# A change to a kernel

A Trainium2 kernel in Tile. Each change is traced through the code before it is run; then its result is given, and at the end why.

## The inputs

From the reference program:

~~~python
D_MODEL = 1024
BATCH = 1
SEQ = 4096
DEPTH = 1
CHUNK = 64
Q_BLOCK = 128
D_MIX = D_MODEL
W_ATTN = D_MIX // 2
W_RWKV = D_MIX - W_ATTN
ATTN_HEAD_DIM = 64
ATTN_HEADS = W_ATTN // (2 * ATTN_HEAD_DIM)
RWKV_HEAD_DIM = 64
RWKV_HEADS = W_RWKV // RWKV_HEAD_DIM
DECAY_LORA = max(32, int(round(1.8 * D_MODEL ** 0.5 / 32)) * 32)
AAA_LORA = max(32, int(round(1.8 * D_MODEL ** 0.5 / 32)) * 32)
RMS_EPS = 1e-6
SUBLN_EPS = 1e-5
GN_EPS = 1e-5 * RWKV_HEAD_DIM
SPLITS = (W_ATTN, W_ATTN, W_ATTN, W_ATTN,
          W_RWKV, W_RWKV, W_RWKV, DECAY_LORA, AAA_LORA, W_RWKV)
D_IN = sum(SPLITS)
SHIFT_WIDTH = 3 * W_RWKV + DECAY_LORA + AAA_LORA
kernel_name = "hymba_diffattn_rwkv7_chunk_causal"
_first_inputs = setup_inputs
_narrow_inputs = setup_inputs
~~~

The reference program's inputs, by name, type and shape:

~~~text
x: float32 [1, 4096, 1024]
norm_g: float32 [1, 1024]
w_in: float32 [1, 1024, 4224]
lambda_q1: float32 [1, 64]
lambda_k1: float32 [1, 64]
lambda_q2: float32 [1, 64]
lambda_k2: float32 [1, 64]
subln_g: float32 [1, 128]
shift_mu: float32 [1, 1664]
w0: float32 [1, 512]
w2: float32 [1, 64, 512]
a0: float32 [1, 512]
a2: float32 [1, 64, 512]
k_k: float32 [1, 512]
k_a: float32 [1, 512]
r_k: float32 [1, 8, 64]
ln_x_g: float32 [1, 512]
ln_x_b: float32 [1, 512]
w_out: float32 [1, 1024, 1024]
final_g: float32 [1024]
~~~

## The kernel

This version passes the check below. Parts that the changes do not touch are left out, as marked.

~~~python
import math
from contextlib import ExitStack
import concourse.bass as bass
import concourse.tile as tile
from concourse import mybir
from concourse.masks import make_identity
from concourse._compat import with_exitstack
F32 = mybir.dt.float32
F32R = mybir.dt.float32r
I32 = mybir.dt.int32
AF = mybir.ActivationFunctionType
ALU = mybir.AluOpType
AX = mybir.AxisListType
PSUM = bass.MemoryType.PSUM
DRAM = bass.MemoryType.DRAM
C_Q, C_K, C_V, C_GA, C_R, C_KB, C_VB, C_WA, C_GB = 0, 512, 1024, 1536, 2048, 2560, 3072, 3584, 3712
LAM_INIT = 0.8 - 0.6 * math.exp(-0.3 * 0)
NEG_HALF_E = -0.5 * math.exp(-0.5)
RMS_EPS = 1e-6
SUBLN_EPS = 1e-5
# ... lines 21 to 32 stand in the diff
def rr(ap):
    return ap.bitcast(F32R)
@with_exitstack
def hymba_kernel(
    ctx: ExitStack,
    tc: tile.TileContext,
    x, norm_g, w_in, lambda_q1, lambda_k1, lambda_q2, lambda_k2, subln_g, shift_mu,
    w0, w2, a0, a2, k_k, k_a, r_k, ln_x_g, ln_x_b, w_out, final_g,
    out,
    phases=(1, 2, 3),
    scratch=None,
):
    nc = tc.nc
    S, D = x.shape[1], x.shape[2]
    KD = D // 128
    NB = S // BT
    NU = S // 256
    x, out = x[0], out[0]
    w_in, w_out = w_in[0], w_out[0]
    cst = ctx.enter_context(tc.tile_pool(name="cst", bufs=1))
    dram = ctx.enter_context(tc.tile_pool(name="dram", bufs=1, space=DRAM))
    def scr(name, shape, dt=F32):
        if scratch is not None and name in scratch:
# ... lines 56 to 59 left out
    v_d = scr("v_d", [S, 512])
    ga_d = scr("ga_d", [S, 512])
    rb_d = scr("rb_d", [4, 128, S])
    kb_d = scr("kb_d", [4, 128, S])
    wa_d = scr("wa_d", [128, S])
    vb_d = scr("vb_d", [S + 1, 512])
    gb_d = scr("gb_d", [S, 512])
    mix_d = scr("mix_d", [S, D])
    ws_d = scr("ws_d", [17, 4, 128, 1024])
# ... lines 69 to 74 left out
    def rsqrt(dst, src, scale, eps):
        n = src.shape[-1]
        nc.gpsimd.tensor_scalar(dst, src, scale, eps, ALU.mult, ALU.add)
        nc.gpsimd.tensor_tensor(dst, dst, mhalf[: src.shape[0], :n], ALU.pow)
# ... lines 79 to 88 left out
def _phase1(ctx, tc, nc, e):
    x, w_in, norm_g, shift_mu = e["x"], e["w_in"], e["norm_g"], e["shift_mu"]
    S, D, KD, NB, NU = e["S"], e["D"], e["KD"], e["NB"], e["NU"]
    ident, rsqrt = e["ident"], e["rsqrt"]
    q_d, k_d, v_d, ga_d = e["q_d"], e["k_d"], e["v_d"], e["ga_d"]
    rb_d, kb_d, wa_d, vb_d, gb_d, mix_d = e["rb_d"], e["kb_d"], e["wa_d"], e["vb_d"], e["gb_d"], e["mix_d"]
    ws_d = e["ws_d"]
    NT = BT // 256
    rp = ctx.enter_context(tc.tile_pool(name="rp", bufs=1))
    rt2 = ctx.enter_context(tc.tile_pool(name="rt2", bufs=W["tb1"]))
    sml = ctx.enter_context(tc.tile_pool(name="sml", bufs=2))
    c1 = ctx.enter_context(tc.tile_pool(name="c1", bufs=1))
    xp = ctx.enter_context(tc.tile_pool(name="xp", bufs=1))
    xtp = ctx.enter_context(tc.tile_pool(name="xtp", bufs=1))
    wsp = ctx.enter_context(tc.tile_pool(name="wsp", bufs=W["wb"]))
    pop = ctx.enter_context(tc.tile_pool(name="pop", bufs=1))
    stg = ctx.enter_context(tc.tile_pool(name="stg", bufs=W["sb"]))
    ps_g = ctx.enter_context(tc.tile_pool(name="ps_g", bufs=3, space=PSUM))
    ps_c = ctx.enter_context(tc.tile_pool(name="ps_c", bufs=1, space=PSUM))
    ps_y = ctx.enter_context(tc.tile_pool(name="ps_y", bufs=1, space=PSUM))
    ps_j = ctx.enter_context(tc.tile_pool(name="ps_j", bufs=W["pj"], space=PSUM))
    def pair_cols(dst, src):
        for hf in range(2):
            nc.sync.dma_start(dst[64 * hf:64 * hf + 64], src[0, 256 * hf:256 * hf + 256].rearrange("(p f) -> f p", p=4))
    def stack_rows(dst, src):
        for hf in range(2):
            lo = 256 * (1 - hf)
            nc.sync.dma_start(dst[64 * hf:64 * hf + 64], src[:, lo:lo + 256].to_broadcast([64, 256]))
    bg = {}
    xh = xtp.tile([128, KD, BT], F32R, name="xh")
    xl = xtp.tile([128, KD, BT], F32R, name="xl")
    assert NT == 2
    xraw = {}
    def x_load(b, t):
# ... lines 123 to 129 stand in the diff
    def x_norm(b, t, junk=None):
        for xv in xraw[b, t]:
            ss = sml.tile([128, 2], F32, tag="ss", name="ss")
            for hf in range(2):
                jk = ps_g.tile([128, 512], F32, tag="pg", name="jk") if junk is None else junk
                nc.scalar.activation(jk, xv[:, 512 * hf:512 * hf + 512], AF.Square, accum_out=ss[:, hf:hf + 1])
            rs = sml.tile([128, 1], F32, tag="rs", name="rs")
            nc.vector.tensor_tensor(rs, ss[:, 0:1], ss[:, 1:2], ALU.add)
            rsqrt(rs, rs, 1.0 / D, RMS_EPS)
            nc.vector.tensor_scalar_mul(xv, xv, rs)
    def x_trans(b, t):
        xs = xraw.pop((b, t))
        ts = slice(256 * t, 256 * t + 256)
        for k2 in range(KD // 2):
            pt = ps_g.tile([128, 2, 256], F32, tag="pg", name="pt")
            for kk in range(2):
                k = 2 * k2 + kk
                for s in range(2):
                    nc.tensor.transpose(pt[:, kk, 128 * s:128 * s + 128], xs[s][:, 128 * k:128 * k + 128], ident)
            for kk in range(2):
                k = 2 * k2 + kk
# ... lines 151 to 240 stand in the diff
            nc.scalar.activation(o, po, AF.Copy, scale=om_f[:, gi:gi + 1])
            mu = mu_f[:, gi:gi + 1]
            nc.vector.scalar_tensor_tensor(o[:, 1:512], in0=po[:, 0:511], scalar=mu, in1=o[:, 1:512], op0=ALU.mult, op1=ALU.add)
            nc.vector.scalar_tensor_tensor(o[:, 0:1], in0=carry[:, gi:gi + 1], scalar=mu, in1=o[:, 0:1], op0=ALU.mult, op1=ALU.add)
            nc.vector.tensor_copy(carry[:, gi:gi + 1], po[:, 511:512])
            nc.sync.dma_start(dst[:, t0:t0 + 512], o)
        return f
    def ev_split(dst, h, t0):
        def f(po):
            a = stg.tile([128, 512], F32R, tag="st", name="sh")
            b = stg.tile([128, 512], F32R, tag="st", name="sl")
            nc.scalar.copy(a, po)
            nc.vector.tensor_tensor(b, po, fr(a), ALU.subtract)
# ... lines 254 to 321 stand in the diff
    HELD = min(NB, W["held"])
# ... lines 323 to 340 stand in the diff
    UN = {}
    cdone, odone, bvd = [0], [0], [0]
    pre = {}
    def tmp(nm):
        return rt2.tile([128, 2, 256], F32, tag="tmp", name=nm)
    def load_rk(u, hp):
        t0 = 256 * u
        p2 = slice(2 * hp, 2 * hp + 2)
        rr_, kr = tmp("rr"), tmp("kr")
        nc.sync.dma_start(rr_, rb_d[p2, :, t0:t0 + 256].rearrange("j p t -> p j t"))
        nc.sync.dma_start(kr, kb_d[p2, :, t0:t0 + 256].rearrange("j p t -> p j t"))
        return rr_, kr
    def p_load(u):
        wa = sml.tile([128, 256], F32, tag="wa", name="wa", bufs=1)
        nc.sync.dma_start(wa, wa_d[:, 256 * u:256 * u + 256])
        pre[u] = (wa, load_rk(u, 0))
    p1done, gsdone = [0], [0]
    PU = {}
    def p1_unit(u):
        while odone[0] < 2 * (u - 2) or cdone[0] < 4 * (u - 1) or gsdone[0] < u:
            yield 1
        ARF = rp.tile([128, 4, 4, 2, 64], F32, tag="ARF", name="ARF", bufs=2)
        WC = sml.tile([128, 4, 4], F32, tag="WC", name="WC", bufs=3)
        BON = sml.tile([128, 4, 4], F32, tag="BON", name="BON", bufs=3)
        RN = sml.tile([128, 4, 4], F32, tag="RN", name="RN", bufs=3)
        rnv = RN.rearrange("p (a b) j -> p a b j", b=2)
        wa, nx = pre.pop(u)
# ... lines 368 to 371 left out
        for i in range(2):
            hi, lo = slice(64 * i, 64 * i + 64), slice(64 - 64 * i, 128 - 64 * i)
            nc.scalar.copy(wah[i][hi], wa[hi])
            nc.vector.tensor_tensor(wah[i][lo], wa[hi], fr(wah[i][hi]), ALU.subtract)
        yield W["a0"]
        for hp in range(2):
            p2 = slice(2 * hp, 2 * hp + 2)
            rv, kr = nx
            pw = ps_g.tile([128, 2, 256], F32, tag="pg", name="pw")
            pa = ps_g.tile([128, 2, 256], F32, tag="pg", name="pa")
            for j in range(2):
                for i, po in enumerate((pw, pa)):
                    nc.tensor.matmul(po[:, j], lrh[i][:, 2 * hp + j], wah[i], start=True, stop=False)
                    nc.tensor.matmul(po[:, j], lrl[i][:, 2 * hp + j], wah[i], start=False, stop=True)
            q2 = tmp("q2")
# ... lines 387 to 389 left out
            lw = tmp("lw")
            tha = tmp("tha")
            for j in range(2):
                nc.scalar.activation(lw[:, j], pw[:, j], AF.Tanh, scale=0.5, bias=w0h[:, 2 * hp + j:2 * hp + j + 1])
            pss = ps_g.tile([128, 2, 2, 2], F32, tag="pg", name="pss")
# ... lines 395 to 411 left out
            f = tmp("f")
# ... lines 413 to 415 left out
            ec = sml.tile([128, 8, 65], F32, tag="ec", name="ec", bufs=1)
# ... lines 417 to 428 left out
            nc.vector.tensor_tensor(arv[:, :, 1], v3(rv), ec[:, :, 1:65], ALU.mult)
            rk = rv
            nc.gpsimd.tensor_tensor(rk, rv, km, ALU.mult)
# ... lines 432 to 435 left out
            for hf in range(2):
                sl = slice(64 * hf, 64 * hf + 64)
                nc.vector.tensor_tensor(bkv[sl, :, 1 - hf], v3(km)[sl], v3(en)[sl], ALU.mult)
# ... lines 439 to 441 left out
            for hf in range(2):
                sl = slice(64 * hf, 64 * hf + 64)
                nc.vector.scalar_tensor_tensor(bkv[sl, :, hf], in0=v3(tha)[sl], scalar=-0.5, in1=v3(en)[sl], op0=ALU.mult, op1=ALU.mult)
            yield W["a8"]
            pbn = ps_g.tile([128, 2, 2, 2], F32, tag="pg", name="pbn")
# ... lines 447 to 451 left out
            yield W["ba"]
            bov = BON.rearrange("p (a b) j -> p a b j", b=2)
            for par in range(2):
                for hf in range(2):
                    nc.scalar.copy(bov[64 * hf:64 * hf + 64, :, par, p2], pbn[64 * par:64 * par + 64, :, :, 1 - hf])
            yield W["a9"]
        PU[u] = (ARF, WC, BON, RN, BKF)
    def p2_unit(u):
        while u not in PU:
            yield 1
        ARF, WC, BON, RN, BKF = PU.pop(u)
# ... lines 463 to 465 left out
        for c in range(4):
            while cdone[0] < 4 * u + c + 1 - W["gb"]:
                yield 1
            GS[c] = rp.tile([128, 4, 2, 128], F32, tag="GS", name="GS", bufs=W["gb"])
            bkt[c] = rp.tile([128, 4, 128], F32, tag="bkt", name="bkt", bufs=W["gb"])
            pgs = [ps_g.tile([128, 4, 128], F32, tag="pg", name="pgg") for _ in range(2)]
            for j in range(4):
                for h in range(2):
                    sl = slice(64 * h, 64 * h + 64)
                    nc.tensor.matmul(
                        pgs[h][:, j], BKF[sl, j, c].rearrange("p s t -> p (s t)"),
                        ARF[sl, j, c].rearrange("p s t -> p (s t)"), start=True, stop=True)
# ... lines 478 to 481 left out
            pbk = ps_g.tile([128, 4, 128], F32, tag="pg", name="pbk")
# ... lines 483 to 485 left out
            nc.scalar.copy(bkt[c], pbk)
            for q in range(4):
                sl = slice(32 * q, 32 * q + 32)
                nc.scalar.copy(DG[sl, 4 * c:4 * c + 4], GS[c][sl, :, q // 2, 32 * (q % 2):32 * (q % 2) + 32])
# ... lines 490 to 495 left out
        nc.gpsimd.iota(TL, pattern=[[1, 32], [-2, 16]], base=0, channel_multiplier=0, allow_small_or_imprecise_dtypes=True)
# ... lines 497 to 512 left out
        pz = ps_g.tile([128, 16, 32], F32, tag="pg", name="pz")
# ... lines 514 to 521 left out
        while cdone[0] < 4 * (u - 1):
            yield
        Zs = rp.tile([128, 16, 32], F32, tag="e2", name="Zs", bufs=3)
        nc.scalar.copy(Zs[32:64], pz[32:64])
        nc.vector.tensor_copy(Zs[96:128], pz[96:128])
        for q in range(4):
            sl = slice(32 * q, 32 * q + 32)
            nc.scalar.copy(TT[sl, :, 32 * (q % 2):32 * (q % 2) + 32], DT[sl])
        for c in range(4):
            for h in range(2):
                sl = slice(64 * h, 64 * h + 64)
                nc.gpsimd.tensor_scalar(GS[c][sl, :, h, 0:64], ARF[sl, :, c, 0], 1.0, 0.0, ALU.mult, ALU.add)
        yield W["b6"]
        pt = ps_g.tile([128, 16, 32], F32, tag="pg", name="ptt")
# ... lines 536 to 542 left out
        nc.scalar.copy(TT[0:32, :, 32:64], pt[0:32])
# ... lines 544 to 547 left out
    def load_v(g):
        t0 = 128 * g
        vs = rp.tile([128, 2, 256], F32, tag="vs", name="vs", bufs=2)
        vp = rp.tile([128, 2, 256], F32, tag="vp", name="vp", bufs=1)
        for hf in range(2):
            cl = slice(256 * (1 - hf), 256 * (1 - hf) + 256)
            sl = slice(64 * hf, 64 * hf + 64)
            nc.sync.dma_start(vs[sl], vb_d[t0 + 1:t0 + 129, cl].rearrange("(c p) d -> p c d", p=64))
            nc.sync.dma_start(vp[sl], vb_d[t0:t0 + 128, cl].rearrange("(c p) d -> p c d", p=64))
        return vs, vp
    def shift_v(vs, vp):
        nc.gpsimd.tensor_tensor(vp, vp, vs, ALU.subtract)
# ... lines 560 to 562 left out
        return rp.tile([128, 4, 4, 64], F32, tag="svu", name="svu", bufs=2)
    def fill_v(svu, vs, c):
        src = vs[:, c].rearrange("p (o n) -> p o n", o=1)
        lo = svu[0:64].rearrange("p (a b) j d -> p a b (j d)", b=2)[:, :, 1]
        hi = svu[64:128].rearrange("p (a b) j d -> p a b (j d)", b=2)[:, :, 0]
        nc.scalar.copy(lo, src[0:64].broadcast_to([64, 2, 256]))
        nc.vector.tensor_copy(hi, src[64:128].broadcast_to([64, 2, 256]))
    posts = []
    def c_stream():
        svu = new_svu()
# ... lines 573 to 575 left out
        py = None
        for ch in range(4 * NU):
            u, c = divmod(ch, 4)
            while u not in UN:
# ... lines 580 to 582 left out
                pl = ps_y.tile([128, 2, 4, 64], F32, tag="py", name="pl").rearrange("p a b c -> p (a b c)")
                nc.tensor.matmul(pl[:, 0:1], orow, lam, start=True, stop=True)
                nc.vector.tensor_copy(e["nlam"], pl[:, 0:1])
            if c % 2 == 0:
                while odone[0] < ch // 2 - 1:
                    yield
                if vnext is not None:
                    vs = vnext
                else:
                    vs, vp = load_v(ch // 2)
                    yield W["c0"]
# ... lines 594 to 600 left out
            if c % 2 == 1 and vnext is not None:
# ... lines 602 to 612 left out
            for j in range(4):
                for h in range(2):
                    sl = slice(64 * h, 64 * h + 64)
                    nc.tensor.matmul(pu[sl, j], TT[sl, 4 * c + j], xs[sl, j], start=True, stop=True)
            if c % 2 == 0:
                py = ps_y.tile([128, 2, 4, 64], F32, tag="py", name="py")
            for j in range(4):
                for h in range(2):
                    sl = slice(64 * h, 64 * h + 64)
                    ot = slice(64 * (1 - h), 64 * (1 - h) + 64)
                    nc.tensor.matmul(py[ot, c % 2, j], ARF[sl, j, c, 1], svu[sl, h, j],
                                     start=(c % 2 == 0 and j == 0), stop=False, skip_group_check=True)
# ... lines 625 to 627 left out
            if vnext is None and ch + 2 < 4 * NU and c % 2 == 0 and bvd[0] >= ch // 2 and done_r[0] * BT >= 64 * (ch + 4):
                vnext, vp = load_v(ch // 2 + 1)
            yield W["c5"]
            for h in range(2):
                sl = slice(64 * h, 64 * h + 64)
                nc.vector.tensor_tensor(svu[sl, 2 + h], pu[sl], RN[sl, c].rearrange("p (j o) -> p j o", o=1).to_broadcast([64, 4, 64]), ALU.mult)
# ... lines 634 to 637 left out
            for j in range(4):
                for h in range(2):
                    sl = slice(64 * h, 64 * h + 64)
                    ot = slice(64 * (1 - h), 64 * (1 - h) + 64)
                    nc.tensor.matmul(py[ot, c % 2, j], GS[c][:, j, h, 64:128], svu[:, 2 + h, j],
                                     start=False, stop=(c % 2 == 1 and j == 3), skip_group_check=True)
                if j == 1:
                    yield W["c7"]
            for h in range(2):
                sl = slice(64 * h, 64 * h + 64)
                nc.vector.tensor_tensor(nsv[sl, h], pst[sl], svu[sl, h], ALU.add)
            for h in range(2):
                sl = slice(64 * h, 64 * h + 64)
                nc.vector.tensor_tensor(nsv[sl, h], nsv[sl, h], WC[sl, :, c:c + 1].to_broadcast([64, 4, 64]), ALU.mult)
            if c % 2 == 1 and vnext is not None:
# ... lines 653 to 655 left out
            if c % 2 == 1:
                posts.append((ch // 2, py, vs, BON))
            cdone[0] += 1
            if c == 3:
                UN.pop(u)
    def g8(a):
        return a.rearrange("p c (j d) -> p (c j) d", d=64)
    def o_stream():
        for g in range(2 * NU):
            while not posts:
                yield
            _, py, vs, BON = posts.pop(0)
            t0, c2 = 128 * g, g % 2
            yv = pop.tile([128, 2, 256], F32, tag="yv", name="yv")
            nc.scalar.copy(yv, py.rearrange("p c j d -> p c (j d)"))
            bon = BON[:, 2 * c2:2 * c2 + 2].rearrange("p c (j o) -> p (c j) o", o=1)
            bv = pop.tile([128, 2, 256], F32, tag="bv", name="bv")
# ... lines 673 to 680 left out
            sq = pop.tile([128, 2, 256], F32, tag="sq", name="sq")
# ... lines 682 to 686 left out
            gb = pop.tile([128, 2, 256], F32, tag="sq", name="gb")
            for hf in range(2):
                cl = slice(256 * (1 - hf), 256 * (1 - hf) + 256)
                nc.sync.dma_start(gb[64 * hf:64 * hf + 64], gb_d[t0:t0 + 128, cl].rearrange("(c p) d -> p c d", p=64))
            yield W["o3"]
            yield W["o4"]
            nc.vector.tensor_tensor(g8(yv), g8(yv), vr.unsqueeze(2).broadcast_to([128, 8, 64]), ALU.mult)
            nc.vector.tensor_tensor(yv, yv, lng.unsqueeze(1).broadcast_to([128, 2, 256]), ALU.mult)
            yield W["o5"]
            nc.vector.tensor_tensor(yv, yv, bv, ALU.add)
            nc.vector.scalar_tensor_tensor(yv.rearrange("p c d -> p (c d)"), in0=yv.rearrange("p c d -> p (c d)"), scalar=0.5, in1=gb.rearrange("p c d -> p (c d)"), op0=ALU.mult, op1=ALU.mult)
            for hf in range(2):
                sl = slice(64 * hf, 64 * hf + 64)
                cl = 512 + 256 * (1 - hf)
                nc.sync.dma_start(mix_d[t0:t0 + 128, cl:cl + 256].rearrange("(c p) d -> p c d", p=64), yv[sl])
            odone[0] += 1
            yield W["o6"]
    def p1_stream():
        for u in range(NU):
            while done_r[0] * BT < 256 * (u + 1):
                yield 1
            p_load(u)
            yield W["ld"]
            yield from p1_unit(u)
    def p2_stream():
        for u in range(NU):
            yield from p2_unit(u)
    for n, (kind, b) in enumerate(order):
# ... lines 715 to 738 stand in the diff
    pair_cols(mu_f[:, 1:5], shift_mu[:, 0:512])
    pair_cols(mu_f[:, 5:9], shift_mu[:, 512:1024])
    om_f = c1.tile([128, 9], F32, name="om_f")
    nc.vector.tensor_scalar(om_f, mu_f, -1.0, 1.0, ALU.mult, ALU.add)
    carry = c1.tile([128, 9], F32, name="carry")
    nc.vector.memset(carry, 0.0)
    for _ in range(W["ms"]):
        next(mg)
    mu_v = c1.tile([128, 256], F32, name="mu_v")
    stack_rows(mu_v, shift_mu[:, 1024:1536])
    lng = c1.tile([128, 256], F32, name="lng")
    stack_rows(lng, e["ln_x_g"])
    lnb = c1.tile([128, 256], F32, name="lnb")
    stack_rows(lnb, e["ln_x_b"])
    w0h = c1.tile([128, 4], F32, name="w0h")
    pair_cols(w0h, e["w0"])
    nc.vector.tensor_scalar_mul(w0h, w0h, 0.5)
    a0h = c1.tile([128, 4], F32, name="a0h")
    pair_cols(a0h, e["a0"])
    nc.vector.tensor_scalar_mul(a0h, a0h, 0.5)
    kkg = c1.tile([128, 4], F32, name="kkg")
    pair_cols(kkg, e["k_k"])
# ... lines 761 to 767 left out
    w2a2 = tmp("w2a2").rearrange("p a (b d) -> p a b d", d=64).rearrange("p a (q h) d -> p (a q) h d", h=2)
# ... lines 769 to 774 left out
    for i in range(2):
        hi = slice(64 * i, 64 * i + 64)
        for k in range(2):
            nc.scalar.copy(lrh[i][64 * k:64 * k + 64], wlv[hi])
        for k in range(2):
            nc.vector.tensor_tensor(lrl[i][64 * k:64 * k + 64], wlv[hi], fr(lrh[i][hi]), ALU.subtract)
# ... lines 781 to 793 left out
    for hf in range(2):
        sl = gmask[64 * hf:64 * hf + 64]
        nc.gpsimd.affine_select(out=sl[:, 0], in_=sl[:, 0], pattern=[[1, 64]], compare_op=ALU.is_gt, fill=0.0, base=0, channel_multiplier=-1)
        nc.gpsimd.affine_select(out=sl[:, 1], in_=sl[:, 1], pattern=[[1, 64]], compare_op=ALU.is_ge, fill=0.0, base=0, channel_multiplier=-1)
# ... lines 798 to 801 left out
    nc.gpsimd.iota(lane, pattern=[[0, 1]], base=0, channel_multiplier=1)
# ... lines 803 to 808 left out
    nc.sync.dma_start(vb_d[0:1, :], TTs[0].rearrange("p a b -> p (a b)")[0:1, 0:512])
    lt = pop.tile([128, 512], F32, tag="yv", name="lt")
    lv = lt[0:1, 0:256].rearrange("o (i d) -> o i d", i=4)
    for i, n in enumerate(("lambda_q1", "lambda_k1", "lambda_q2", "lambda_k2")):
# ... lines 813 to 820 left out
    orow = pop.tile([128, 512], F32, tag="bv", name="orow")[0:1, 0:128]
    nc.vector.memset(orow, 1.0)
    nc.vector.tensor_tensor(lam, ls[:, 1:2], ls[:, 0:1], ALU.subtract)
    nc.vector.tensor_scalar_add(lam, lam, -LAM_INIT)
    with ExitStack():
        side = [p1_stream(), p2_stream(), c_stream(), o_stream()]
        wait = {g: 0 for g in side}
        dfl = dict(zip(side, W["df"]))
        def tick():
            for g in list(side):
# ... lines 831 to 833 left out
                try:
                    wait[g] = (next(g) or dfl[g]) - 1
                except StopIteration:
                    side.remove(g)
        for _ in mg:
            tick()
        while side:
# ... lines 841 to 844 left out
def _phase2(ctx, tc, nc, e):
    S = e["S"]
    ident, mhalf, zcol, nlam = e["ident"], e["mhalf"], e["zcol"], e["nlam"]
    q_d, k_d, v_d, ga_d, mix_d = e["q_d"], e["k_d"], e["v_d"], e["ga_d"], e["mix_d"]
    NR = S // 128
    NKB = S // 1024
    c2 = ctx.enter_context(tc.tile_pool(name="c2", bufs=1))
    qp = ctx.enter_context(tc.tile_pool(name="qp", bufs=4))
    sml = ctx.enter_context(tc.tile_pool(name="sml2", bufs=8))
# ... lines 854 to 858 left out
    kk = ctx.enter_context(tc.tile_pool(name="kk", bufs=4))
# ... lines 860 to 862 left out
    ps_o = ctx.enter_context(tc.tile_pool(name="ps_o", bufs=1, space=PSUM))
# ... lines 864 to 875 left out
    assert sorted(flat) == [(h, i) for h in range(4) for i in range(NR)]
# ... lines 877 to 879 left out
    def op(eng, cost, fn, deps=(), prio=5, lat=None):
        o = Op()
        o.eng, o.cost, o.fn, o.prio = eng, cost, fn, prio
        o.deps = [d for d in dict.fromkeys(deps) if d is not None]
        o.lat = {"PE": 290, "SP": 2200}.get(eng, 130) if lat is None else lat
# ... lines 885 to 887 left out
        for d in o.deps:
            d.outs.append(o)
        o.start = o.end = None
        ops.append(o)
        return o
    RING = 96
    XW = W["xw"]
    RT = RING // 2 * 128
# ... lines 896 to 900 left out
    def load_k(h, b):
        k = (kk if b else kk0).tile([128, 2, 1024], F32, tag="k", name="k")
# ... lines 903 to 905 left out
    def load_v(h, b):
        v = (vv if b else vv0).tile([128, 8, 128], F32, tag="v", name="v")
        nc.sync.dma_start(v, v_d[1024 * b:1024 * b + 1024, 128 * h:128 * h + 128].rearrange("(n p) d -> p n d", p=128))
        vt[h, b] = v
    def load_q(h, i2):
        ta = qp.tile([128, 2, 256], F32, tag="ta", name="ta")
        tb = qp.tile([128, 2, 256], F32, tag="tb", name="tb")
        for i in range(2):
            src = q_d[h, i].rearrange("m d t -> d m t")[:, :, 256 * i2:256 * i2 + 256]
            nc.sync.dma_start(ta[64 * i:64 * i + 64], src)
            nc.sync.dma_start(tb[64 - 64 * i:128 - 64 * i], src)
        qt[h, i2] = (ta, tb)
    class Feed:
        def __init__(self, keys_of, load, cap, cost, lead):
            self.uses, self.ops, self.prev = {}, {}, {}
            order, hist = [], {}
            for n, r in enumerate(flat):
                for k in keys_of(r):
                    if k not in self.prev:
                        c, bufs = cap(k)
                        hs = hist.setdefault(c, [])
                        self.prev[k] = hs[-bufs] if len(hs) >= bufs else None
                        hs.append(k)
                        order.append(k)
            self.load, self.cost = load, cost
        def get(self, k):
            if k not in self.ops:
                p = self.prev[k]
                self.ops[k] = op("SP", self.cost, lambda: self.load(*k), self.uses.get(p, ()))
            return self.ops[k]
        def use(self, k, o):
            self.uses.setdefault(k, []).append(o)
# ... lines 938 to 941 left out
    def spans(off, n, w):
        res, c = [], 0
        while c < n:
            x = min(n - c, w - c % w, RT - (off + c) % RT)
            res.append((c, (off + c) % (RING * 128), x))
            c += x
        return res
    owner = [None] * RING
    fins = []
    qks, ts, pvs, evs, ttrs = [], [], [], [], []
    prog = {}
    state = {}
    pos = 0
    nrow = {}
    for t, sr in enumerate(srows):
        tot = sum(i + 1 for _, i in sr)
# ... lines 958 to 962 left out
    for ri, (h, i) in enumerate(flat):
        nk = 128 * (i + 1)
        off = pos
        pos = (pos + nk) % (RING * 128)
        st = {}
        t, acc, tot = nrow[h, i]
        nw = (nk + 1023) // 1024 + 1
        gate = fins[ri - 7] if ri >= 7 else None
        ql = QF.get((h, i // 2))
        rt = []
        def a_row(st=st):
# ... lines 974 to 979 left out
            st["ss"] = sml.tile([128, 1], F32, tag="ss2", name="ss")
        qs = slice(128 * (i % 2), 128 * (i % 2) + 128)
        nmx = 0
        for b in range(i // 8 + 1):
            n = min(1024, nk - 1024 * b)
            kl = KF.get((h, b))
            slots = [((off // 128) + 8 * b + j) % RING for j in range(n // 128)]
            wdeps = [owner[x] for x in slots]
            cuts = [(c, ro, x) for c, ro, x in spans(off, nk, 1024) if 1024 * b <= c < 1024 * b + n]
            for m in range(2):
                def qk(h=h, i=i, b=b, m=m, n=n, st=st, qs=qs, first=(b == 0 and m == 0), a_row=a_row):
                    if first:
# ... lines 992 to 1000 left out
                q = op("PE", sum(2 * min(512, n - c) / 2.4 + 6 for c in range(0, n, 512)), qk,
                       [ql, kl, gate, ttrs[-2] if len(ttrs) >= 2 else None], lat=W["pelat"])
                prog[q] = t + (acc + 8 * b + m * n / 256) / tot
                qks.append(q)
                KF.use((h, b), q)
                QF.use((h, i // 2), q)
                for ci, (c, ro, x) in enumerate(cuts):
# ... lines 1008 to 1014 left out
                    rt.append(tt)
                ttrs.append(tt)
            nmx += len(cuts)
        def f_nm(st=st, n=nmx):
            nc.vector.tensor_reduce(st["nm"], st["mx"][:, :, :n], AX.X, ALU.max, negate=True)
        nm = op("DVE", 75, f_nm, rt, prio=0)
        ex, le = [], 0
        for c, ro, x in spans(off, nk, XW if ri < len(flat) - W["xn"] else W["xl"]):
            for m in range(2):
                def f_ex(m=m, ro=ro, x=x, st=st, j=le):
                    nc.scalar.activation(rg(m, ro, x), rg(m, ro, x), AF.Exp, bias=st["nm"][:, m:m + 1],
                                         accum_out=st["lp"][:, m, j:j + 1])
                ex.append(op("ACT", 0.833 * x + 280, f_ex, [nm], prio=5))
            le += 1
        def f_ls(st=st, n=le):
            nc.vector.tensor_reduce(st["ls"], st["lp"][:, :, :n], AX.X, ALU.add)
        def f_rl(st=st):
            nc.vector.reciprocal(st["rl"], st["ls"])
        def f_rho(st=st):
# ... lines 1034 to 1039 left out
        for c, ro, x in spans(off, nk, W["cw"]):
# ... lines 1041 to 1044 left out
            cb.append((c, x, op("DVE", x / 0.96 + 130, f_cb, [rho], prio=2)))
        ng = (i + 4) // 4
        pv = None
        for g in range(ng):
            n = min(4, i + 1 - 4 * g)
            def f_t(g=g, n=n, off=off, st=st):
                tp = ps_t.tile([128, 4, 128], F32, tag="tp", name="tp")
                for j in range(n):
                    c = (off + 512 * g + 128 * j) % (RING * 128)
                    nc.tensor.transpose(tp[:, j], rg(0, c, 128), ident)
                st["tp", g] = tp
            tq = op("PE", 110 * n, f_t,
                    [y for c, x, y in cb if c < 512 * g + 128 * n and c + x > 512 * g] + [evs[-W["tb"]] if len(evs) >= W["tb"] else None],
                    lat=W["pelat"])
            prog[tq] = t + W["lag2"] + (acc + 4 * g) / tot
            ts.append(tq)
            for j in range(n):
                owner[((off // 128) + 4 * g + j) % RING] = tq
            def f_ev(g=g, n=n, st=st):
                pt = pp.tile([128, 4, 128], F32, tag="pt", name="pt", bufs=W["pb"])
                nc.scalar.copy(pt[:, :n], st.pop(("tp", g))[:, :n])
                st["pt", g] = pt
            ev = op("ACT", 107 * n + 52, f_ev, [tq, pvs[-W["pb"]] if len(pvs) >= W["pb"] else None], prio=1)
            evs.append(ev)
            def f_pv(g=g, n=n, h=h, i=i, st=st):
                if g == 0:
                    st["po"] = ps_o.tile([128, 128], F32, tag="po", name="po")
                pt = st.pop(("pt", g))
                for j in range(n):
                    kb = 4 * g + j
                    nc.tensor.matmul(st["po"], pt[:, j], vt[h, kb // 8][:, kb % 8], start=(kb == 0), stop=(kb == i))
            vl = VF.get((h, g // 2))
            dp = [ev, vl, pv]
            if g == 0:
                dp.append(state.get("o1"))
            pv = op("PE", 218 * n, f_pv, dp, lat=W["pelat"])
            prog[pv] = t + W["lag2"] + (acc + 4 * g) / tot - 0.01
            pvs.append(pv)
            VF.use((h, g // 2), pv)
        def f_ga(h=h, i=i, st=st):
            st["ga"] = pp.tile([128, 128], F32, tag="ga", name="ga")
            nc.sync.dma_start(st["ga"], ga_d[128 * i:128 * i + 128, 128 * h:128 * h + 128])
        def f_g1(st=st):
            nc.gpsimd.tensor_tensor(st["ga"], st["ga"], sgc, ALU.mult)
        def f_o1(st=st):
            st["o1"] = pp.tile([128, 128], F32, tag="o1", name="o1")
            nc.scalar.activation(st["o1"], st["po"], AF.Copy, scale=st["rl"][:, 0:1])
        def f_sq(st=st):
            st["oq"] = pp.tile([128, 128], F32, tag="oq", name="oq")
            nc.scalar.activation(st["oq"], st["o1"], AF.Square, accum_out=st["ss"])
        def f_s1(st=st):
            nc.gpsimd.tensor_scalar(st["ss"], st["ss"], 1.0 / 128, SUBLN_EPS, ALU.mult, ALU.add)
        def f_s2(st=st):
            nc.gpsimd.tensor_tensor(st["ss"], st["ss"], mhalf[:, :1], ALU.pow)
        def f_g2(st=st):
            nc.gpsimd.tensor_scalar(st["ga"], st["ga"], st["ss"], 0.0, ALU.mult, ALU.add)
        def f_oq(st=st):
            nc.gpsimd.tensor_tensor(st["oq"], st["o1"], st["ga"], ALU.mult)
        late = ri >= len(flat) - W["le"]
# ... lines 1104 to 1114 left out
        fins.append(op("ACT", 60, f_st, [o], prio=0, lat=2200) if late else op("SP", 700, f_st, [o], prio=0))
# ... lines 1116 to 1119 left out
    def release(o):
        rdy[o] = max([d.end + (d.lat if d.eng != o.eng else SELF[d.eng]) for d in o.deps], default=0.0)
        ready[o.eng].append(o)
    n0 = 0
    for o in ops:
        if o.eng == "SP" and not o.deps and n0 < W["l0"]:
            n0 += 1
            o.cost = o.lat = 0
        if o.left == 0:
            release(o)
    order = []
    while len(order) < len(ops):
        be, bt = None, None
        for k, l in ready.items():
            if l:
                x = max(free[k], min(rdy[o] for o in l))
                if bt is None or x < bt:
                    be, bt = k, x
        c = [o for o in ready[be] if rdy[o] <= bt + 1e-9]
        if be == "PE":
            o = min(c, key=lambda o: (prog[o], o.seq))
        else:
            o = min(c, key=lambda o: (o.prio, o.seq))
# ... lines 1143 to 1145 left out
        order.append(o)
        for z in o.outs:
            z.left -= 1
            if z.left == 0:
                release(z)
# ... lines 1151 to 1156 left out
def _phase3(ctx, tc, nc, e):
    S, D, KD = e["S"], e["D"], e["KD"]
    ident, rsqrt, x, out, w_out, mix_d = e["ident"], e["rsqrt"], e["x"], e["out"], e["w_out"], e["mix_d"]
    NR = S // 128
    c3a = ctx.enter_context(tc.tile_pool(name="c3a", bufs=1, reuse_waits="tile"))
    jp = ctx.enter_context(tc.tile_pool(name="jp3", bufs=3, reuse_waits="tile"))
    sml = ctx.enter_context(tc.tile_pool(name="sml3", bufs=24, reuse_waits="tile"))
    c3b = ctx.enter_context(tc.tile_pool(name="c3b", bufs=1, reuse_waits="tile"))
    c3c = ctx.enter_context(tc.tile_pool(name="c3c", bufs=1, reuse_waits="tile"))
    c3d = ctx.enter_context(tc.tile_pool(name="c3d", bufs=1, reuse_waits="tile"))
# ... lines 1167 to 1169 left out
    xp = ctx.enter_context(tc.tile_pool(name="xp3", bufs=6, reuse_waits="tile"))
    c3e = ctx.enter_context(tc.tile_pool(name="c3e", bufs=1, reuse_waits="tile"))
    ps_t = ctx.enter_context(tc.tile_pool(name="ps_t3", bufs=3, space=PSUM, reuse_waits="tile"))
    ps_o = ctx.enter_context(tc.tile_pool(name="ps_o3", bufs=4, space=PSUM, reuse_waits="tile"))
# ... lines 1174 to 1192 left out
    def proj(r):
        mh, ml = mt.pop(r)
        xv = xi.pop(r)
        for f in range(2):
            po = ps_o.tile([128, 512], F32, tag="po", name="po")
# ... lines 1198 to 1203 left out
            if r == NR - 1:
                if f == 0:
                    jk = jp.tile([128, D], F32, tag="jk", name="jk")
                    s2 = sml.tile([128, 2], F32, tag="ss3", name="s2")
                nc.scalar.activation(jk[:, fs], xv[:, fs], AF.Square, accum_out=s2[:, f:f + 1])
        if r < NR - 1:
            jk = jp.tile([128, D], F32, tag="jk", name="jk")
            ss = sml.tile([128, 2], F32, tag="ss3", name="ss")[:, 0:1]
            nc.scalar.activation(jk, xv, AF.Square, accum_out=ss)
        else:
            ss = s2[:, 0:1]
# ... lines 1215 to 1224 left out
    raw = []
    wl = [c3e.tile([128, D], F32R, name=f"wol{KD - 1 - k}") for k in range(KD)][::-1]
    for k in range(KD):
        raw.append((c3a if k < 5 else c3b).tile([128, D], F32, name=f"wr{k}"))
# ... lines 1229 to 1231 left out
    for k in range(KD):
        wh.append((c3b if k < 1 else c3c if k < 3 else c3d).tile([128, D], F32R, name=f"woh{k}"))
# ... lines 1234 to 1254 left out
def kernel(**inputs):
# ... lines 1256 to 1262 left out
    for name in _INS:
        a = _np.ascontiguousarray(inputs[name])
        arrays[f"in_{name}_dram"] = a
        args.append(nc.dram_tensor(f"in_{name}_dram", a.shape, _mybir.dt.from_np(a.dtype), kind="ExternalInput").ap())
    for i, (shape, dtype) in enumerate(_OUTS):
        dt = _mybir.dt.from_np(_np.dtype(dtype))
        args.append(nc.dram_tensor(f"out_{i}_dram", shape, dt, kind="ExternalOutput").ap())
# ... lines 1270 to 1274 left out
~~~

## The check

Each version is built for the chip and then run in the instruction-level simulator with its race detector on. The run must end, and the outputs must be finite and agree with the reference within bounds. A version can fail by a data race, a semaphore race, a deadlock, NaN or inf, wrong values, a read of memory that it has not written, or a refusal by the build. The simulator fills memory that was never written with NaN and refuses most reads of bytes that still belong to an earlier tile. Tile gives a tile its slot at its first write; tiles of one tag take their slots in the order in which the code first writes them, while other ready work may be reordered; a deadlock over slots is found when the kernel is built.

## Change 1, to the kernel above

~~~diff
--- before.py
+++ after.py
@@ -21,12 +21,12 @@
 GN_EPS = 1e-5 * 64
 BT = 512
 W = dict(
-    xn=2, xl=1024, sw=1024, np=2, le=3, l0=8, gb=5, pj=3, sb=4, wb=6, tb1=7, wm=0,
+    xn=2, xl=1024, sw=1024, np=2, le=3, l0=8, gb=5, pj=3, sb=4, wb=8, tb1=7, wm=0,
     xw=2048, cw=512, pl=1, pelat=330, tb=3, pb=3, lag2=2.0, ms=40, a0=2, a1=2, a2=2, a3=2,
     a4=2, a5=2, a6=2, a7=2, a8=2, a9=2, b0=2, b1=2, b2=2, b3=2, b4=2, b5=2,
     b6=2, b7=2, b8=1, b9=1, c0=10, c1=8, c2=2, c3=2, c4=1, c5=1, c6=2, c7=3,
     c8=2, o0=2, o1=4, o2=2, o3=4, o4=2, o5=2, o6=1, held=5, el=1, pz=18, ld=14,
-    ba=2, df=[2, 2, 2, 2],
+    ba=2,  df=[2, 2, 2, 2],
 )
 def fr(ap):
     return ap.bitcast(F32)
@@ -123,7 +123,7 @@
         xs = []
         for s in range(2):
             r0 = b * BT + t * 256 + s * 128
-            xv = xp.tile([128, D], F32, tag=f"xv{t}{s}", name="xv")
+            xv = xp.tile([128, D], F32, tag="xv", name="xv", bufs=2)
             nc.sync.dma_start(xv, x[r0:r0 + 128, :])
             xs.append(xv)
         xraw[b, t] = xs
@@ -151,90 +151,92 @@
                 nc.scalar.activation(xh[:, k, ts], pt[:, kk], AF.Copy, scale=g_t[:, k:k + 1])
                 nc.vector.scalar_tensor_tensor(xl[:, k, ts], in0=pt[:, kk], scalar=g_t[:, k:k + 1], in1=fr(xh[:, k, ts]), op0=ALU.mult, op1=ALU.subtract)
             yield
-    wq = []
-    wt, wr, wkey = {}, {}, {}
-    def w_tile(i, q):
-        w = wsp.tile([128, 2, 2, 256], F32R, tag="w", name="w")
-        wt[i, q] = (w[:, 0], w[:, 1])
-        return w
-    def w_kept(i, q):
-        n = wq[i][1]
-        return ws_d[wkey[wq[i][0][0][0]], q][:, :4 * n].rearrange("p (a k c) -> p a k c", a=2, k=2)
-    def w_raw(i, q):
-        if i >= len(wq) or not wq[i][2]:
+    RING = W["wb"]
+    jobs, tiles, first_tile = [], [], []
+    wt, wr, wkey, seen = {}, {}, {}, {}
+    nprep, nraw, nuse = [0], [0], [0]
+    def w_kept(n):
+        key, q, _, _, w = tiles[n]
+        return ws_d[key, q % 4][:, :4 * w].rearrange("p (a k c) -> p a k c", a=2, k=2)
+    half, xfree = [None], [False]
+    def raw_next():
+        while True:
+            n = nraw[0]
+            if n >= len(tiles) or not tiles[n][3] or (n >= RING and (not xfree[0] or len(wr) >= 4)):
+                return
+            nraw[0] += 1
+            if n < RING:
+                raw = tmp("raw")
+            else:
+                if n % 2 == 0:
+                    half[0] = xp.tile([128, D], F32, tag="xv", name="xr", bufs=2)
+                raw = half[0][:, 512 * (n % 2):512 * (n % 2) + 512].rearrange("p (k c) -> p k c", k=2)
+            raw_load(n, raw)
+            wr[n] = raw
+    def raw_load(n, raw):
+        _, q, cols, _, w = tiles[n]
+        if cols[0][1] == 512:
+            nc.sync.dma_start(raw.rearrange("p k c -> p (k c)"), w_in[128 * q:128 * q + 128, cols[0][0]:cols[0][0] + 512])
+        else:
+            src = w_in[256 * q:256 * q + 256, :].rearrange("(k p) c -> p k c", p=128)
+            if len(cols) == 1:
+                c, cw = cols[0]
+                nc.sync.dma_start(raw[:, :, 0:cw], src[:, :, c:c + cw])
+            else:
+                rv = raw.rearrange("p k (i u c) -> p k i u c", i=2, u=2)
+                for kk in range(2):
+                    for uu, (c, cw) in enumerate(cols):
+                        nc.sync.dma_start(rv[:, kk, :, uu], src[:, kk, c:c + cw].rearrange("p (i c) -> p i c", i=2))
+    def prep():
+        n = nprep[0]
+        if n >= len(tiles):
             return
-        cols, n, _ = wq[i]
-        raw = stg.tile([128, 2, 256], F32, tag="st", name="raw")
-        src = w_in[256 * q:256 * q + 256, :].rearrange("(k p) c -> p k c", p=128)
-        if len(cols) == 1:
-            c, w = cols[0]
-            nc.sync.dma_start(raw[:, :, 0:w], src[:, :, c:c + w])
-        else:
-            rv = raw.rearrange("p k (i u c) -> p k i u c", i=2, u=2)
-            for kk in range(2):
-                for uu, (c, w) in enumerate(cols):
-                    nc.sync.dma_start(rv[:, kk, :, uu], src[:, kk, c:c + w].rearrange("p (i c) -> p i c", i=2))
-        wr[i, q] = raw
-    def w_split(i, q):
-        if i >= len(wq) or not wq[i][2]:
+        nprep[0] += 1
+        _, _, _, fresh, w = tiles[n]
+        t = wsp.tile([128, 2, 2, 256], F32R, tag="w", name="w")
+        wt[n] = t
+        if not fresh:
+            nc.sync.dma_start(fr(t[:, :, :, :w]), w_kept(n))
             return
-        n = wq[i][1]
-        raw = wr.pop((i, q))
-        w = w_tile(i, q)
-        nc.scalar.copy(w[:, 0, :, :n], raw[:, :, :n])
-        nc.vector.tensor_tensor(w[:, 1, :, :n], raw[:, :, :n], fr(w[:, 0, :, :n]), ALU.subtract)
-        nc.sync.dma_start(w_kept(i, q), fr(w[:, :, :, :n]))
-    def w_load(i, q):
-        if i >= len(wq) or wq[i][2]:
-            return
-        n = wq[i][1]
-        w = w_tile(i, q)
-        nc.sync.dma_start(fr(w[:, :, :, :n]), w_kept(i, q))
-    def w_start(i):
-        w_load(i, 0)
-        w_load(i, 1)
-        for q in range(3):
-            w_raw(i, q)
-    def w_hook(i, first, last, k):
-        if last and k == 1:
-            w_load(i + 1, 2)
-        if last and k == 3:
-            w_load(i + 1, 3)
-        if first and k == 2:
-            w_split(i + 1, 0)
-            w_raw(i + 1, 3)
-        if first and k == 5:
-            w_split(i + 1, 1)
-        if last and k == 5:
-            w_split(i + 1, 2)
-        if last and k == 6:
-            w_split(i + 1, 3)
-    def mm3(po, ah, al, bh, bl, k, start=None):
-        nc.tensor.matmul(po, ah, bh, start=(k == 0) if start is None else start, stop=False, skip_group_check=start is not None)
-        nc.tensor.matmul(po, ah, bl, start=False, stop=False, skip_group_check=start is not None)
-        nc.tensor.matmul(po, al, bh, start=False, stop=(k == KD - 1), skip_group_check=start is not None)
-    def fm_groups(i, parts, evacs):
+        raw = wr.pop(n)
+        nc.scalar.copy(t[:, 0, :, :w], raw[:, :, :w])
+        nc.vector.tensor_tensor(t[:, 1, :, :w], raw[:, :, :w], fr(t[:, 0, :, :w]), ALU.subtract)
+        raw_next()
+        nc.sync.dma_start(w_kept(n), fr(t[:, :, :, :w]))
+    def release(n):
+        assert n == nuse[0], (n, nuse[0])
+        nuse[0] += 1
+        wt.pop(n)
+        prep()
+    def mm3(po, ah, al, bh, bl, k):
+        nc.tensor.matmul(po, ah, bh, start=(k == 0), stop=False)
+        nc.tensor.matmul(po, ah, bl, start=False, stop=False)
+        nc.tensor.matmul(po, al, bh, start=False, stop=(k == KD - 1))
+    def fm_groups(n0, parts, evacs):
         for p, c0 in enumerate(parts):
             po = ps_j.tile([128, BT], F32, tag="pj", name="pjf")
             sl = slice(c0, c0 + 128)
             for k in range(KD):
-                h, l = wt[i, k // 2]
-                mm3(po, h[:, k % 2, sl], l[:, k % 2, sl], xh[:, k], xl[:, k], k)
-                w_hook(i, p == 0, p == len(parts) - 1, k)
+                w = wt[n0 + k // 2]
+                mm3(po, w[:, 0, k % 2, sl], w[:, 1, k % 2, sl], xh[:, k], xl[:, k], k)
+                if p == len(parts) - 1 and k % 2 == 1:
+                    release(n0 + k // 2)
                 yield
             evacs[p](po)
-    def tm_group(i, t, evac, side_x=None):
-        po = ps_j.tile([128, 2, 256], F32, tag="pj", name="pjt")
+    def tm_part(n0, ss, evac, last, side_x=None):
+        pos = [ps_j.tile([128, BT], F32, tag="pj", name="pjt") for _ in ss]
         for k in range(KD):
-            h, l = wt[i, k // 2]
-            for s in range(2):
-                sl = slice(256 * t + 128 * s, 256 * t + 128 * s + 128)
-                mm3(po[:, s], xh[:, k, sl], xl[:, k, sl], h[:, k % 2], l[:, k % 2], k, start=(k == 0 and s == 0))
-            w_hook(i, t == 0, t == NT - 1, k)
-            if side_x is not None and k % 2 == 1:
-                next(side_x, None)
-            yield
-        evac(po)
+            for s, po in zip(ss, pos):
+                w = wt[n0 + k]
+                sl = slice(128 * s, 128 * s + 128)
+                mm3(po, xh[:, k, sl], xl[:, k, sl], w[:, 0].rearrange("p a c -> p (a c)"), w[:, 1].rearrange("p a c -> p (a c)"), k)
+                if last and s == ss[-1]:
+                    release(n0 + k)
+                if side_x is not None:
+                    next(side_x, None)
+                yield
+        for s, po in zip(ss, pos):
+            evac(s)(po)
     def ev_shift(gi, dst, t0):
         def f(po):
             o = stg.tile([128, 512], F32, tag="st", name="st")
@@ -254,68 +256,78 @@
             for i, o in enumerate((a, b)):
                 nc.sync.dma_start(dst[h, i].rearrange("m d t -> (m d) t")[:, t0:t0 + 512], fr(o))
         return f
-    def ev_tok(dst, c0, t0, gate):
+    def ev_tok(dst, t0, gate):
         def f(po):
-            o = stg.tile([128, 2, 256], F32, tag="st", name="st")
+            o = stg.tile([128, 512], F32, tag="st", name="st")
             if gate:
                 nc.scalar.activation(o, po, AF.Tanh, scale=0.5)
                 nc.vector.scalar_tensor_tensor(o, in0=o, scalar=1.0, in1=po, op0=ALU.add, op1=ALU.mult)
             else:
                 nc.scalar.copy(o, po)
-            nc.sync.dma_start(dst[t0:t0 + 256, c0:c0 + 256].rearrange("(a p) c -> p a c", p=128), o)
+            nc.sync.dma_start(dst[t0:t0 + 128, :], o)
         return f
+    def paced(g, steps):
+        for n in range(64):
+            if n in steps:
+                next(g, None)
+            yield
+    def x_half1(b):
+        yield
+        x_norm(b, 1)
+        yield
+        yield from x_trans(b, 1)
+        if b == 0:
+            xfree[0] = True
+            raw_next()
+    def x_half0(b):
+        yield from x_trans(b, 0)
+        x_load(b, 1)
+        yield
     def tile_job(i, kind, parts, evs, nxt):
-        w_start(i + 1)
+        n0 = first_tile[i]
         if kind == "f":
             assert not bg
-            yield from fm_groups(i, parts, [ev(0) for ev in evs])
-        else:
-            if nxt is not None:
-                for t in range(NT):
-                    x_norm(nxt, t)
-            sx = None
-            for t in range(NT):
-                if t in bg:
-                    yield from bg.pop(t)
-                yield from tm_group(i, t, evs[0](t), sx)
-                if nxt is not None:
-                    if t == 0:
-                        sx = x_trans(nxt, 0)
-                    elif t == 1:
-                        yield from sx
-                        bg[1] = x_trans(nxt, 1)
-        for q in range(4):
-            wt.pop((i, q))
+            yield from fm_groups(n0, parts, [ev(0) for ev in evs])
+            return
+        if nxt is not None:
+            x_load(nxt, 0)
+        half1 = bg.pop(1, None)
+        side = paced(x_half1(half1), (1, 3, 5, 7, 9, 11, 13)) if half1 is not None else None
+        for s in range(2):
+            yield from tm_part(n0, (s,), evs[0], False, side)
+            if s == 0 and nxt is not None:
+                x_norm(nxt, 0)
+        if side is not None:
+            for _ in side:
+                pass
+        side = paced(x_half0(nxt), (1, 3, 5, 7, 8)) if nxt is not None else None
+        yield from tm_part(n0, (2, 3), evs[0], True, side)
+        if nxt is not None:
+            for _ in side:
+                pass
+            bg[1] = nxt
     def tiles_r(b):
         T0 = b * BT
-        r = [([(C_WA, 128)], 128, "f", [0], [lambda t2: ev_shift(0, wa_d, T0 + 512 * t2)])]
+        tok = lambda base, dst, gate: ([(base, 512)], 256, "t", None, [lambda s: ev_tok(dst, T0 + 128 * s, gate)])
+        r = [tok(C_VB, vb_d[1:], False)]
         for base, dst, g0 in ((C_R, rb_d, 1), (C_KB, kb_d, 5)):
             for j in range(2):
                 evs = [
                     (lambda t2, i=i, j=j, g0=g0, dst=dst: ev_shift(g0 + 2 * j + i, dst[2 * j + i], T0 + 512 * t2)) for i in range(2)
                 ]
                 r.append(([(base + 128 * j, 128), (base + 256 + 128 * j, 128)], 256, "f", [0, 128], evs))
-        if b:
-            r.append(r.pop(0))
-        for base, dst, gate in ((C_VB, vb_d[1:], False), (C_GB, gb_d, True)):
-            for j in range(2):
-                r.append(([(base + 256 * j, 256)], 256, "t", None,
-                          [lambda t, j=j, dst=dst, gate=gate: ev_tok(dst, 256 * j, T0 + 256 * t, gate)]))
-        if b:
-            r.insert(0, r.pop(5))
+        r.append(([(C_WA, 128)], 128, "f", [0], [lambda t2: ev_shift(0, wa_d, T0 + 512 * t2)]))
+        r.append(tok(C_GB, gb_d, True))
         return r
     def tiles_a(b):
         T0 = b * BT
-        r = []
+        tok = lambda base, dst, gate: ([(base, 512)], 256, "t", None, [lambda s: ev_tok(dst, T0 + 128 * s, gate)])
+        r = [tok(C_V, v_d, False)]
         for base, dst in ((C_Q, q_d), (C_K, k_d)):
             for j in range(2):
                 evs = [(lambda t2, i=i, j=j, dst=dst: ev_split(dst, 2 * j + i, T0 + 512 * t2)) for i in range(2)]
                 r.append(([(base + 256 * j, 256)], 256, "f", [0, 128], evs))
-        for base, dst, gate in ((C_V, v_d, False), (C_GA, ga_d, True)):
-            for j in range(2):
-                r.append(([(base + 256 * j, 256)], 256, "t", None,
-                          [lambda t, j=j, dst=dst, gate=gate: ev_tok(dst, 256 * j, T0 + 256 * t, gate)]))
-        r.insert(0, r.pop(4))
+        r.append(tok(C_GA, ga_d, True))
         return r
     done_r = [0]
     order = []
@@ -323,18 +335,14 @@
     for b in range(NB - HELD):
         order += [("r", b), ("a", b)]
     order += [("r", b) for b in range(NB - HELD, NB)] + [("a", b) for b in reversed(range(NB - HELD, NB))]
-    tl = []
     def main():
-        for t in range(NT):
-            yield from x_trans(0, t)
-        for q in range(4):
-            w_split(0, q)
-            if q == 0:
-                w_raw(0, 3)
-        for i, (k, parts, evs, nxt, pre, rdone) in enumerate(tl):
-            if pre is not None:
-                for t in range(NT):
-                    x_load(pre, t)
+        x_norm(0, 0)
+        yield from x_trans(0, 0)
+        x_load(0, 1)
+        bg[1] = 0
+        for _ in range(RING):
+            prep()
+        for i, (k, parts, evs, nxt, rdone) in enumerate(jobs):
             yield from tile_job(i, k, parts, evs, nxt)
             if rdone:
                 done_r[0] += 1
@@ -715,24 +723,23 @@
         ts = tiles_r(b) if kind == "r" else tiles_a(b)
         nb = order[n + 1][1] if n + 1 < len(order) else b
         for m, (cols, w, k, parts, evs) in enumerate(ts):
-            kept = cols[0][0] in wkey
-            wkey.setdefault(cols[0][0], len(wkey))
-            wq.append((cols, w, not kept))
+            c = cols[0][0]
+            seen[c] = seen.get(c, 0) + 1
+            first_tile.append(len(tiles))
+            for q in range(4 if k == "f" else 8):
+                key = (c, q // 4)
+                wkey.setdefault(key, len(wkey))
+                tiles.append((wkey[key], q, cols, seen[c] == 1, w))
             nxt = nb if (m == len(ts) - 1 and nb != b) else None
-            pre_b = nb if (m == len(ts) - 2 and nb != b) else None
-            tl.append((k, parts, evs, nxt, pre_b, kind == "r" and m == len(ts) - 1))
+            jobs.append((k, parts, evs, nxt, kind == "r" and m == len(ts) - 1))
     x_load(0, 0)
     g_t = c1.tile([128, KD], F32, name="g_t")
     nc.sync.dma_start(g_t, norm_g[0].rearrange("(k p) -> p k", p=128))
-    for q in range(3):
-        w_raw(0, q)
-    x_load(0, 1)
+    raw_next()
     if W["wm"]:
         pwm = ps_j.tile([128, 2, 256], F32, tag="pj", name="pwm").rearrange("p a b -> p (a b)")
         for _ in range(W["wm"]):
             nc.tensor.matmul(pwm[:, 0:128], ident, ident, start=True, stop=True)
-    x_norm(0, 0)
-    x_norm(0, 1, rt2.tile([128, 512], F32, tag="tmp", name="jk"))
     mg = main()
     mu_f = c1.tile([128, 9], F32, name="mu_f")
     nc.sync.dma_start(mu_f[:, 0:1], shift_mu[0, 1536:1664].rearrange("(p o) -> p o", o=1))
~~~

### Trace

1. Hunks in order.
- `W`: `wb` 6 to 8, the slots of tag `w` and `RING`.
- `x_load`: four tags `xv{t}{s}` become one tag `xv`, `bufs=2`.
- Weight feed: `raw_next`, `prep`, `release` replace the hooks. Raw tiles come from `tmp("raw")` (pool `rt2`, 7 slots) for n < 8 and from tag `xv` (`xr`) afterwards. `mm3` loses `start`. `tm_part` uses one `pj` tile [128, 512] per 128 tokens.
- `ev_tok`, `paced`, `x_half0/1`, `tile_job`, `tiles_r/a`: 512-wide token jobs, x loaded by halves.
- `main`: `x_norm(0, 0)`, `x_trans(0, 0)`, `x_load(0, 1)`, eight `prep()`.
- Table build: `tiles`, `first_tile`, `jobs`, keys `(c, q // 4)`; the prologue calls `raw_next()`.

2. Space. `wsp` gains 2 slots of 2·2·256·4 = 4096 bytes per partition. `xp` goes from 4 to 2 slots of 4096. The net change is zero. PSUM `pj` tiles remain one bank each.

3. Tile numbering. NB = 8 and HELD = 5, so `order` starts r0, a0, r1, a1, r2, a2, r3. `tiles_r` gives 8+16+4+8 = 36 tiles: VB 0–7, R 8–15, KB 16–23, WA 24–27, GB 28–35. `tiles_a` gives 8+16+8 = 32: V 36–43, Q and K 44–59, GA 60–67. Tiles 0–67 are fresh. Keys: 2+4+1+2 = 9 and 2+4+2 = 8, total 17, equal to the first dimension of `ws_d`. Key 16 is the highest.

4. Eight raw loads into 7 `tmp` slots. The prologue's `raw_next()` issues n = 0..7 and stops at n = 8, since `xfree[0]` is false. The eighth write waits for raw 0 to be released by the split in `prep()` number 0. `x_trans` yields 4 times, so the fifth `next(mg)` reaches the `prep()` loop, within `ms=40`. Does that split depend on anything issued behind the eighth load on `nc.sync`? `g_t` and `x_load(0, 0)` are issued before it. `mu_f` comes after and serves only `ev_shift`. `x_load(0, 1)` comes after but the split does not read it. `x_norm` uses a `pg` tile as junk. Raw 0 is freed, and `w2a2 = tmp(...)` is written after all eight splits.

5. Tag `xv` at the start. `x_load(0, 0)` fills both slots and `x_trans(0, 0)` reads them. `x_load(0, 1)` then takes them. In job 0 each `tm_part(n0, (s,), ...)` calls `next(side_x)` 8 times, so s = 0, 1 give paced n = 0..15. Step 1 meets the first `yield`, step 3 runs `x_norm(0, 1)`, steps 5, 7, 9, 11 run k2 = 0..3, and step 13 sets `xfree` and calls `raw_next()`. That allocates `xr` for n = 8, 9 and for n = 10, 11, then stops at `len(wr) >= 4`. All readers of the x tiles are already traced, so both slots pass cleanly.

6. Steady state of `xr`. `release(0)` preps tile 8, popping raw 8 and loading 12. Tile 12 is even and needs a third `xr`, which waits for the tile holding 8 and 9. Raw 9 is read at `prep` 9, called from `release(1)` after the next matmuls. Is there a cycle? The split of 9 needs the raw 9 load (issued earlier) and the `w` slot of tile 1, freed by the k = 1 matmuls on resident weights. The store `w_kept(8)` comes after the blocked load in the code; it frees only the slot of tile 8, wanted at prep 16. With 4 `st` slots and at most two stores per evacuation, the scalar queue still reaches the next split. The stall ends.

7. Last fresh tiles against `x_load(1, 0)`. Job r0 has `nb == b`, so `nxt` is None there. The first `nxt` is the GA job of a0, n0 = 60. At its start tiles 0–59 are released, so `nprep` = 8 + 60 = 68 = number of fresh tiles. Every raw tile is consumed before `x_load(nxt, 0)`, and `raw_next` returns on `not tiles[68][3]`. The `xv` slots are free.

8. Overwrites of `xh`/`xl`. In a `nxt` job, `x_half0` writes columns 0:256 during `tm_part(n0, (2, 3), ...)`, which reads `slice(256, 384)` and `slice(384, 512)`. Parts s = 0, 1 are traced earlier. Steps 1, 3, 5, 7 transpose and step 8 runs `x_load(nxt, 1)` after the last reader. The next job starts with a token job (VB or V), which pops `bg[1]` and rewrites columns 256:512 while reading s = 0, 1. The side stream is drained before s = 2, 3. `bg` is empty when `assert not bg` runs. At r7 followed by a7, `nb == b` and x is kept, as needed. Each write lands between the correct readers.

9. Token weights. `cols[0][1] == 512` loads `w_in[128*q : +128, c : c+512]` flat. With w = 256 the split covers all of `t[:, 0]` and `t[:, 1]`, and `w[:, 0].rearrange("p a c -> p (a c)")` is 512 contiguous columns for k = q. The output is [128, 512] fp32; the Trainium skill, "PSUM — Partial Sum Buffer", limits one matmul output to one 512-value bank, which this fills exactly. `w_kept` uses `ws_d[key, q % 4]`, with q = 5 mapping to key `(c, 1)`, row 1, both on store and reload. For WA, w = 128: only `[:, :, :, :128]` is written, and `fm_groups` reads `slice(0, 128)`.

10. Accumulation. `pos` holds two separate `pj` tiles for s = 2, 3. Two live tiles occupy different banks, so each `start=(k == 0)` clears only its own bits. With `pj=3`, the pair takes the third slot and the slot of s = 0, whose evacuation is already traced. The next job's first tile takes the slot of s = 1. No tile waits on a later instruction.

11. Release order. `fm_groups` releases n0..n0+3 in the last part at k = 1, 3, 5, 7. `tm_part` releases n0+k after s = 3 reads it. This is ascending, satisfying the assert. A token job needs all 8 tiles live, and at its start `nprep` = n0 + 8 with 8 slots.

12. Reload from `ws_d`. Tile 68 reads the key stored at prep 0; tile 128 (GA of a1) reads what prep 60 stored. Both pass through the DRAM pool tile `ws_d`, written earlier in trace order, so Tile draws the dependency. The body of `scr` (lines 56–59) is left out.

13. Outputs. `ev_tok(dst, T0 + 128*s)` writes `dst[t0:t0+128, :]`, width 512, covering 512 rows per block. For `vb_d[1:]` the last row is 4096, inside S+1. `done_r` increments after the GB job, including its evacuations. `p1_stream` starts its loads only after that, when the `raw` tiles of tag `tmp` are long released.

14. Weighing. No fault was followed to a failure. The riskiest new access is the sharing of tag `xv` between `xr` halves and x tiles, where a slot deadlock could arise. It is closed by `n >= RING and (not xfree[0] or len(wr) >= 4)` at the start and by the count 60 + 8 = 68 at the end. The eighth `tmp("raw")` on 7 slots is second and closed in step 4. The forecast is a pass.

Verdict before the run: it passes the check (chance of passing: 82 in 100).

### Result

The version passed the check. It also gave the right result on a Trainium2 chip.

## Why change 1 passed

A near version deadlocked:

~~~text
DeadlockException: Deadlock detected!
Tile w_2164 (needed by I-2165, InstDMACopy from kernel.py::194) is waiting for a slot of tag 'w' (without tag= or offset=, a tile's tag is its name) of pool 'wsp' (bufs=8); all of that tag's slots are held by w_1741, w_1757, w_1779, w_1799, w_1910, w_1930, w_1950, w_1972.
Tile sl_1992 (needed by I-1994, InstTensorTensor from kernel.py::251) is waiting for a slot of tag 'st' of pool 'stg' (bufs=4); all of that tag's slots are held by raw_1933, raw_1953, raw_1975, sh_1991.
[cut]
~~~

From that version to this one (the hunks that bear on the fault; 5 others are left out):

~~~diff
--- before.py
+++ after.py
@@ -124,5 +124,5 @@
         for s in range(2):
             r0 = b * BT + t * 256 + s * 128
-            xv = xp.tile([128, D], F32, tag=f"xv{s}", name="xv")
+            xv = xp.tile([128, D], F32, tag="xv", name="xv", bufs=2)
             nc.sync.dma_start(xv, x[r0:r0 + 128, :])
             xs.append(xv)
@@ -157,29 +157,35 @@
     nprep, nraw, nuse = [0], [0], [0]
     def w_kept(n):
-        key, q, _, _, _, w = tiles[n]
-        return ws_d[key, q % 4][:, :4 * w]
+        key, q, _, _, w = tiles[n]
+        return ws_d[key, q % 4][:, :4 * w].rearrange("p (a k c) -> p a k c", a=2, k=2)
+    half, xfree = [None], [False]
     def raw_next():
-        while nraw[0] < len(tiles) and not tiles[nraw[0]][3]:
+        while True:
+            n = nraw[0]
+            if n >= len(tiles) or not tiles[n][3] or (n >= RING and (not xfree[0] or len(wr) >= 4)):
+                return
             nraw[0] += 1
-        if nraw[0] >= len(tiles):
-            return
-        n = nraw[0]
-        nraw[0] += 1
-        _, q, cols, _, _, w = tiles[n]
-        raw = stg.tile([128, 2, 256], F32, tag="st", name="raw")
-        if w == 256 and cols[0][1] == 512:
+            if n < RING:
+                raw = tmp("raw")
+            else:
+                if n % 2 == 0:
+                    half[0] = xp.tile([128, D], F32, tag="xv", name="xr", bufs=2)
+                raw = half[0][:, 512 * (n % 2):512 * (n % 2) + 512].rearrange("p (k c) -> p k c", k=2)
+            raw_load(n, raw)
+            wr[n] = raw
+    def raw_load(n, raw):
+        _, q, cols, _, w = tiles[n]
+        if cols[0][1] == 512:
             nc.sync.dma_start(raw.rearrange("p k c -> p (k c)"), w_in[128 * q:128 * q + 128, cols[0][0]:cols[0][0] + 512])
-            wr[n] = raw
-            return
-        src = w_in[256 * q:256 * q + 256, :].rearrange("(k p) c -> p k c", p=128)
-        if len(cols) == 1:
-            c, cw = cols[0]
-            nc.sync.dma_start(raw[:, :, 0:cw], src[:, :, c:c + cw])
         else:
-            rv = raw.rearrange("p k (i u c) -> p k i u c", i=2, u=2)
-            for kk in range(2):
-                for uu, (c, cw) in enumerate(cols):
-                    nc.sync.dma_start(rv[:, kk, :, uu], src[:, kk, c:c + cw].rearrange("p (i c) -> p i c", i=2))
-        wr[n] = raw
+            src = w_in[256 * q:256 * q + 256, :].rearrange("(k p) c -> p k c", p=128)
+            if len(cols) == 1:
+                c, cw = cols[0]
+                nc.sync.dma_start(raw[:, :, 0:cw], src[:, :, c:c + cw])
+            else:
+                rv = raw.rearrange("p k (i u c) -> p k i u c", i=2, u=2)
+                for kk in range(2):
+                    for uu, (c, cw) in enumerate(cols):
+                        nc.sync.dma_start(rv[:, kk, :, uu], src[:, kk, c:c + cw].rearrange("p (i c) -> p i c", i=2))
     def prep():
         n = nprep[0]
@@ -187,17 +193,15 @@
             return
         nprep[0] += 1
-        key, q, cols, fresh, store, w = tiles[n]
+        _, _, _, fresh, w = tiles[n]
         t = wsp.tile([128, 2, 2, 256], F32R, tag="w", name="w")
         wt[n] = t
-        kept = w_kept(n).rearrange("p (a k c) -> p a k c", a=2, k=2)
         if not fresh:
-            nc.sync.dma_start(fr(t[:, :, :, :w]), kept)
+            nc.sync.dma_start(fr(t[:, :, :, :w]), w_kept(n))
             return
         raw = wr.pop(n)
         nc.scalar.copy(t[:, 0, :, :w], raw[:, :, :w])
         nc.vector.tensor_tensor(t[:, 1, :, :w], raw[:, :, :w], fr(t[:, 0, :, :w]), ALU.subtract)
-        if store:
-            nc.sync.dma_start(kept, fr(t[:, :, :, :w]))
         raw_next()
+        nc.sync.dma_start(w_kept(n), fr(t[:, :, :, :w]))
     def release(n):
         assert n == nuse[0], (n, nuse[0])
@@ -273,4 +277,7 @@
         yield
         yield from x_trans(b, 1)
+        if b == 0:
+            xfree[0] = True
+            raw_next()
     def x_half0(b):
         yield from x_trans(b, 0)
@@ -284,9 +291,11 @@
             return
         if nxt is not None:
-            x_norm(nxt, 0)
+            x_load(nxt, 0)
         half1 = bg.pop(1, None)
         side = paced(x_half1(half1), (1, 3, 5, 7, 9, 11, 13)) if half1 is not None else None
         for s in range(2):
             yield from tm_part(n0, (s,), evs[0], False, side)
+            if s == 0 and nxt is not None:
+                x_norm(nxt, 0)
         if side is not None:
             for _ in side:
~~~

The riskiest place is where the raw weight tiles are staged. A raw tile is loaded ahead and freed only by a later `prep()`, which, past the first eight in `main`, `release` calls after further matmuls.

In the near version the raw tiles came from `stg.tile(..., tag="st", name="raw")`, the 4-slot tag that the evacuations also use. The message shows `raw_1933`, `raw_1953`, `raw_1975` and `sh_1991` holding all four slots, while `sl_1992` in `ev_split` waits for a fifth. Only `raw` tiles can yield first, since `sh` is read by the instruction that writes `sl`. The message is cut; likely those splits wait behind the blocked evacuation, and the `w` ring stalls as well (`w_2164`, a reload by DMA and not a split, waits for a slot). The kernel before the change also staged raw in `st`. There `w_hook` split all four before a job's last evacuation and left at most two held at the earlier one.

This version takes raw out of `st`: `tmp("raw")` for `n < RING`, then halves of `xr` under tag `xv`. `st` now holds evacuations only, at most two each against four slots. The guard `not xfree[0] or len(wr) >= 4` keeps `xr` off `xv` until `x_trans(0, 1)` is traced. All 68 fresh tiles are split before `x_load(nxt, 0)`.

The rule comes from the message and the code: a tag's slots must not be filled by tiles whose release follows and depends on the waiting instruction.

The trace in hindsight. Steps 5 to 7 decided it: the `xfree` guard, the third `xr` waiting only on the split of tile 9, and 60 + 8 = 68 fresh tiles consumed before `x_load(nxt, 0)`. Step 6 named the four `st` slots but did not state that removing `raw` from that tag is what keeps evacuations moving, which the near version's message shows. Step 12 rested on the left-out body of `scr`; the pass with the race detector settles the `ws_d` ordering. The build settles step 4's eighth `tmp("raw")` on 7 slots.

To carry over. When a change prefetches tiles into a shared pool tag, count the slots those tiles hold at each point where another user of the tag allocates, including users that need two at once. Check that each held tile is freed by work traced before that allocation, or by work that does not depend on it.
